# A change to a kernel

A Trainium2 kernel in raw Bass. Each change is traced through the code before it is run; then its result is given, and at the end why.

## The inputs

From the reference program:

~~~python
D_MODEL = 1024
BATCH = 1
SEQ = 512
DEPTH = 2
DEC_BATCH = 8
DEC_SEQ = 4
PAST_LEN = 1024
PAGE_SIZE = 128
HEAD_DIM = 64
R_HEADS = 4
R_WIDTH = R_HEADS * HEAD_DIM
R_DECAY_LORA = 32
R_AAA_LORA = 32
R_GATE_LORA = 64
R_PROJ = 3 * R_WIDTH + R_DECAY_LORA + R_AAA_LORA + R_GATE_LORA
R_SPLITS = [R_WIDTH, 2 * R_WIDTH, 3 * R_WIDTH, 3 * R_WIDTH + R_DECAY_LORA,
            3 * R_WIDTH + R_DECAY_LORA + R_AAA_LORA]
R_GN_EPS = 64e-5
S_Q_HEADS = 8
S_KV_HEADS = 2
S_GROUP = S_Q_HEADS // S_KV_HEADS
S_WIDTH = S_Q_HEADS * HEAD_DIM
S_KV_WIDTH = S_KV_HEADS * HEAD_DIM
S_PROJ = S_WIDTH + 2 * S_KV_WIDTH
WINDOW = 128
ATTN_BLOCK = 128
REL_BUCKETS = 32
REL_MAX_EXACT = 16
REL_MAX_DIST = 128
NEG_INF = -1e30
G_HEADS = 4
G_WIDTH = G_HEADS * HEAD_DIM
G_CONV = 4
G_CHUNK = 64
G_PROJ = 4 * G_WIDTH + 2 * G_HEADS
G_NORM_EPS = 1e-6
MIX_WIDTH = R_WIDTH + S_WIDTH + G_WIDTH
PROJ_DIM = R_PROJ + S_PROJ + G_PROJ
D_FF = 2816
LN_EPS = 1e-5
DN_ALPHA = (2 * DEPTH) ** 0.25
~~~

The reference program's inputs, by name, type and shape:

~~~text
x_prompt: float32 [1, 512, 1024]
x_sample: float32 [8, 4, 1024]
state_rwkv: float32 [2, 8, 4, 64, 64]
state_rwkv_shift: float32 [2, 8, 896]
cache_swa_k: float32 [2, 8, 128, 2, 64]
cache_swa_v: float32 [2, 8, 128, 2, 64]
state_gdn: float32 [2, 8, 4, 64, 64]
state_gdn_conv: float32 [2, 8, 3, 768]
ffn1_w_in: float32 [2, 1024, 5632]
ffn1_w_out: float32 [2, 2816, 1024]
ln1_g: float32 [2, 1024]
ln1_b: float32 [2, 1024]
w_in: float32 [2, 1024, 2696]
rwkv_mu: float32 [2, 896]
rwkv_w0: float32 [2, 256]
rwkv_w_up: float32 [2, 32, 256]
rwkv_a0: float32 [2, 256]
rwkv_a_up: float32 [2, 32, 256]
rwkv_g_up: float32 [2, 64, 256]
rwkv_k_k: float32 [2, 256]
rwkv_k_a: float32 [2, 256]
rwkv_r_k: float32 [2, 4, 64]
rwkv_gn_g: float32 [2, 256]
rwkv_gn_b: float32 [2, 256]
swa_sinks: float32 [2, 8]
rel_table: float32 [32, 8]
gdn_conv_w: float32 [2, 4, 768]
gdn_a_log: float32 [2, 4]
gdn_dt_bias: float32 [2, 4]
gdn_norm_g: float32 [2, 64]
w_out: float32 [2, 1024, 1024]
ln2_g: float32 [2, 1024]
ln2_b: float32 [2, 1024]
ffn2_w_in: float32 [2, 1024, 5632]
ffn2_w_out: float32 [2, 2816, 1024]
ln3_g: float32 [2, 1024]
ln3_b: float32 [2, 1024]
~~~

## The kernel

This version passes the check below. Parts that the changes do not touch are left out, as marked.

~~~python
from contextlib import ExitStack
import numpy as np
import concourse.bass as bass
from concourse import mybir
F32 = mybir.dt.float32
F32R = mybir.dt.float32r
ALU = mybir.AluOpType
ACT = mybir.ActivationFunctionType
AX = mybir.AxisListType
P = 128
D_MODEL, SEQ, DEPTH, DEC_BATCH, DEC_SEQ = 1024, 512, 2, 8, 4
HD = 64
HEADS = 4
R_PROJ, S_PROJ, G_PROJ = 896, 768, 1032
PROJ = R_PROJ + S_PROJ + G_PROJ
D_FF = 2816
# ... lines 17 to 21 left out
KC = D_MODEL // P
FC = D_FF // P
PC = (PROJ + P - 1) // P
LAST_W = PROJ - (PC - 1) * P
# ... lines 26 to 28 left out
N_FFN_IN, N_FFN_OUT = 2 * FC, 3 * KC
BASE_F1I = 0
BASE_F1O = BASE_F1I + N_FFN_IN
BASE_PJ = BASE_F1O + N_FFN_OUT
BASE_WO = BASE_PJ + PC
BASE_F2I = BASE_WO + KC
# ... lines 35 to 57 left out
def constants():
# ... lines 59 to 70 left out
    incl, strict, after = j <= t, j < t, j > t
# ... lines 72 to 90 left out
    for pair in range(2):
        for f in range(P):
            sel[2 * pair + f // HD, pair, f] = 1
# ... lines 94 to 107 left out
M_CST = M_PROJ + PC * NT
# ... lines 109 to 127 left out
M_WORK = 2 * FC * NT
M_FREE = M_WORK + 8 * NT
assert M_FREE + 8 + 6 * P <= ARENA
assert INV_W + 3 * INV_B <= 6 * NT and P <= 8 * 2 * P + 2 * NKEY_S
assert M_TAIL <= M_WORK
START = {"mm_done": 2, "wl_done": 2, "h_done": 2, "z_done": 2, "sq_summed": 2, "z_summed": 1, "xl_done": KC,
         "proj_e": 2, "proj_d": 2}
# ... lines 135 to 141 stand in the diff
    return {e: k + 1 for k, e in enumerate(events)}
INV_PE = in_order([("turned",)]
                  + [e for li in range(1, len(LEVELS)) for e in
                     [("low", li, 0), ("low", li, 1)] + ([("low_s",)] if li == 1 else [("next_s",)] if li == 2 else [])
                     + [(name, li, g) for name in ("t", "v") for g in range(2)]]
                  + [("corner", 0), ("corner", 1), ("side", 0), ("side", 1)])
INV_V = in_order([("start",)]
# ... lines 149 to 153 left out
PER_LAYER.update({"a_in": 2, "a_ln": 8, "a_mm": 2, "a_t": 2, "attn": 5, "attn_h": 5, "attn_l": 5, "attn_out": 32,
# ... lines 155 to 161 left out
                  "lw": 4, "m0_t": 2, "m_next": 16, "neg_max": 5, "newton_end": 8, "par_in": 576, "prep": 4,
# ... lines 163 to 169 left out
def trunk(nc, A, O, layers=DEPTH):
    with ExitStack() as ctx:
# ... lines 172 to 184 left out
        hh = shared.enter_context(nc.sbuf_tensor("hh", [P, FC, NT], F32R))
        hl = shared.enter_context(nc.sbuf_tensor("hl", [P, FC, NT], F32R))
        work = shared.enter_context(nc.sbuf_tensor("work", [P, 8, NT], F32))
        shared.close()
        ar = sb("ar", [P, ARENA])
        s1, s2, nmu, rstd = (work[:, 4 + k, :] for k in range(4))
# ... lines 191 to 195 left out
        def chunk(t, c):
            return t[:, bass.ds(c, 1), 0:NT].rearrange("p a n -> p (a n)")
        LN_SLOT = (0, DEPTH + 1, 2 * DEPTH + 1)
        def affine(k, slot, c):
            return lnp[:, k:k + 1, bass.ds(slot, 1), bass.ds(c, 1)].rearrange("p k a c -> p (k a c)")
        def affine_cols(slot):
            return lnp[:, :, bass.ds(slot, 1), :].rearrange("p k a c -> p (a c) k")
        def col(b, k, n=1):
            return ps[:, b + 1, NH + k:NH + k + n]
        sems, counted = {}, {}
        def sem(name):
            if name not in sems:
                sems[name] = ctx.enter_context(nc.semaphore(name))
            return sems[name]
        def tick(name, by=1):
            counted[name] = counted.get(name, 0) + by
            return sem(name), by
        def at(lay, name, k):
            return lay * PER_LAYER.get(name, 1000) + START.get(name, 0) + k
        def last(lay, name):
            return at(lay, name, counted[name])
        passed = sem("passed")
# ... lines 218 to 225 left out
        w_proj = A["w_in"].rearrange("l (k p) n -> p l k n", p=P)
# ... lines 227 to 229 left out
        proj = ar[:, M_PROJ:M_PROJ + PC * NT].rearrange("p (c n) -> p c n", c=PC)
# ... lines 231 to 313 left out
        def _(sp):
            sp.dma_start(keep[:, :], A["consts"][:, 0:C_KEEP]).then_inc(x_in[0], 16)
            for i in range(TILES):
                sp.dma_start(xin[:, i, :], A["x_prompt"][:, i * P:(i + 1) * P, :].rearrange("b p d -> (b p) d")).then_inc(x_in[min(i, 2)], 16)
            sp.dma_start(xin_s, A["x_sample"].rearrange("b t d -> (b t) d")).then_inc(x_in[2], 16)
            def load(lay, g, u, src):
                sp.wait_ge(sem("wl_done"), at(lay, "wl_done", g + u - 1))
                sp.dma_start(raw[u % 2][:, 0:src.shape[1], 0:src.shape[2]], src).then_inc(raw_in[u % 2], 16)
            def columns(w, lay, blocks, col, width=P):
                return w[:, bass.ds(lay, 1), blocks[0]:blocks[1], bass.ds(col, width)].rearrange("p l k n -> p (l k) n")
            def ffn_weights(lay, n, base):
                with sp.Fori(0, FC) as f:
                    for u, half in enumerate((0, D_FF)):
                        load(lay, base + f * 2, u, columns(w_ffn_in[n], lay, (0, KC), f * P + half))
                with sp.Fori(0, KC // 2) as d:
                    for u in range(6):
                        b0 = sum(G_OUT_BLOCKS[:u % 3])
                        load(lay, base + N_FFN_IN + d * 6, u,
                             columns(w_ffn_out[n], lay, (b0, b0 + G_OUT_BLOCKS[u % 3]), d * (2 * P) + u // 3 * P))
            def one_layer(lay):
                ffn_weights(lay, 0, BASE_F1I)
                for u in range(2):
                    load(lay, BASE_PJ, u, columns(w_proj, lay, (0, KC), u * P))
                sp.wait_ge(sem("mm_done"), at(lay, "mm_done", BASE_PJ))
                sp.sem_inc(passed, 1)
                for u in range(2):
                    load(lay, BASE_PJ + 2, u, columns(w_proj, lay, (0, KC), (2 + u) * P))
# ... lines 341 to 346 stand in the diff
                for h in range(8):
                    get(bias_p[:, h, :], bass.AP(bias_rows.tensor, h * P * ROW + P - 1, [[ROW - 1, P], [1, 2 * P]]))
                get(ar[:, M_BIAS + 8 * 2 * P:M_PAR], bias_samp)
                get(par("sinks"), A["swa_sinks"][bass.ds(lay, 1), :].broadcast_to([P, 8]))
                get(par("sinks_s"), sink_samp[bass.ds(lay, 1), :, :].rearrange("a p j -> (a p) j"))
                get(shift_rows, A["state_rwkv_shift"][bass.ds(lay, 1), :, :].rearrange("a b n -> (a b) n"))
                get(conv_rows, A["state_gdn_conv"][bass.ds(lay, 1), :, :, :].rearrange("a b r n -> (a b r) n"))
# ... lines 354 to 358 left out
                    get(par("lora")[o:o + n, :], A[name][bass.ds(lay, 1), :, :].rearrange("a k n -> (a k) n"))
                for name in ("a0", "k_k", "k_a", "gn_g", "gn_b"):
                    get(par(name), A["rwkv_" + name][bass.ds(lay, 1), :].rearrange("a (c p) -> p (a c)", p=P), True)
                for c in range(2):
                    get(par("r_k")[:, c:c + 1], A["rwkv_r_k"][bass.ds(lay, 1), 2 * c:2 * c + 2, :].rearrange("a h (d x) -> (a h d) x", x=1), True)
                    get(par("norm_g")[64 * c:64 * c + 64, :], A["gdn_norm_g"][bass.ds(lay, 1), :].rearrange("a (d x) -> (a d) x", x=1), True)
                for j in range(4):
# ... lines 366 to 372 stand in the diff
                load(lay, BASE_PJ + PC - 2, 1, columns(w_proj, lay, (0, KC), (PC - 1) * P, LAST_W))
                for u in range(2):
                    load(lay, BASE_WO, u, columns(w_mix, lay, (0, KC), u * P))
                def put(dst, src, name="states_out"):
                    sp.dma_start(dst, src).then_inc(*tick(name, 16))
                def out(name, lay):
# ... lines 379 to 383 left out
                sp.wait_ge(sem("tail_s"), at(lay, "tail_s", 4))
# ... lines 385 to 392 left out
                sp.wait_ge(sem("vt_copied"), at(lay, "vt_copied", 2))
                put(out("p_swa_k", lay).rearrange("a b w j d -> (a b w) (j d)"), ko, "attn_out")
                put(out("p_swa_v", lay).rearrange("a b w j d -> (a b w) (j d)"), vt[:, TILES - 1, :], "attn_out")
                for q in range(4):
                    gd, c = q // 2, q % 2
                    ov = overlays(gd)
                    sp.wait_ge(sem("gram_masked"), at(lay, "gram_masked", 10 * (q + 1)))
                    sp.sem_inc(passed, 1)
                    sp.wait_ge(sem("tok_copied"), at(lay, "tok_copied", 5 * (q + 1)))
                    dst = (ov["s0"] if gd else ov["sl"]).rearrange("p (b n) -> p b n", b=DEC_BATCH)
                    for hp in range(2):
                        src = A["state_gdn" if gd else "state_rwkv"][bass.ds(lay, 1), :, 2 * c + hp, :, :].rearrange("a b m n -> m (a b) n")
                        sp.dma_start(dst[64 * hp:64 * hp + 64], src).then_inc(*tick("state_in", 16))
                    name = "gdn" if gd else "rwkv"
                    if gd:
                        sp.wait_ge(sem("gd_state"), at(lay, "gd_state", c + 1))
                    else:
                        sp.wait_ge(sem("state_ready"), at(lay, "state_ready", 2 * (q + 1)))
# ... lines 411 to 418 left out
                with sp.Fori(1, KC // 2) as c:
                    for u in range(2):
                        load(lay, BASE_WO + c * 2, u, columns(w_mix, lay, (0, KC), c * (2 * P) + u * P))
                ffn_weights(lay, 1, BASE_F2I)
            with sp.Fori(0, layers) as lay:
                one_layer(lay)
            sp.wait_ge(io_low, 2 * TILES + 2)
            sp.dma_start(O["y_prompt"].rearrange("b (i p) d -> p (b i) d", p=P), xin).then_inc(y_out, 16)
            sp.dma_start(O["y_sample"].rearrange("b t d -> (b t) d"), xin_s).then_inc(y_out, 16)
            sp.wait_ge(y_out, 32)
            sp.wait_ge(sem("states_out"), layers * PER_LAYER.get("states_out", 0))
            sp.wait_ge(sem("attn_out"), layers * PER_LAYER.get("attn_out", 0))
            sp.wait_ge(sem("state_out"), layers * PER_LAYER.get("state_out", 0))
        @block.tensor
        def _(pe):
            pe.sem_inc(sem("mm_done"), START["mm_done"])
# ... lines 435 to 448 left out
            def granule(lay, g, u, nblocks, hi, lo, k0, bank, first, last, split_from=None):
                pe.wait_ge(sem("wl_done"), at(lay, "wl_done", g + u + 1))
                for k in range(nblocks):
                    if split_from is not None:
                        pe.wait_ge(sem("xl_done"), at(lay, "xl_done", split_from + k + 1))
                    for n, (w, a) in enumerate(((wh, hi), (wh, lo), (wl, hi))):
                        for h in range(2):
                            n1 = a.shape[2] if h else NH
                            ins = pe.matmul(ps[:, bank + h, 0:n1 - h * NH], w[u % 2][:, k, :], a[:, k0 + k, h * NH:n1],
                                            start=(first and k == 0 and n == 0), stop=(last and k == nblocks - 1 and n == 2))
                ins.then_inc(sem("mm_done"), 1)
            def ffn(lay, ph, base):
                m = 2 * ph
                pe.wait_ge(sem("h_done"), at(lay, "h_done", ph * FC))
                pe.wait_ge(sem("z_done"), at(lay, "z_done", m * KC - 1))
                pe.sem_inc(passed, 1)
# ... lines 465 to 467 left out
                pe.wait_ge(sem("ln_stat"), at(lay, "ln_stat", 5 * m + 2))
                pe.sem_inc(passed, 1)
                for u in range(2, 4):
                    granule(lay, base, u, KC, xh, xl, 0, 2 * u, True, True)
                with pe.Fori(1, FC // 2) as i:
                    for u in range(2):
                        pe.wait_ge(sem("h_done"), at(lay, "h_done", ph * FC + i * 2 + u - 1))
                        granule(lay, base + i * 4, 2 * u, KC, xh, xl, 0, 4 * u, True, True)
                        granule(lay, base + i * 4, 2 * u + 1, KC, xh, xl, 0, 4 * u + 2, True, True)
                pe.wait_ge(sem("h_done"), at(lay, "h_done", (ph + 1) * FC - 1))
                pe.sem_inc(passed, 1)
                for u in range(6):
                    if u < 3:
                        pe.wait_ge(sem("hl_done"), at(lay, "hl_done", ph * FC + sum(G_OUT_BLOCKS[:u + 1])))
                        pe.sem_inc(passed, 1)
                    granule(lay, base + N_FFN_IN, u, G_OUT_BLOCKS[u % 3], hh, hl, sum(G_OUT_BLOCKS[:u % 3]),
                            2 * (u // 3), u % 3 == 0, u % 3 == 2)
                with pe.Fori(1, KC // 2) as d:
                    for u in range(6):
                        if u % 3 == 0:
                            pe.wait_ge(sem("z_done"), at(lay, "z_done", 2 * ph * KC + d * 2 + u // 3 - 1))
                        granule(lay, base + N_FFN_IN + d * 6, u, G_OUT_BLOCKS[u % 3], hh, hl, sum(G_OUT_BLOCKS[:u % 3]),
                                2 * (u // 3), u % 3 == 0, u % 3 == 2)
            def norm_sums(lay, m):
                pe.wait_ge(sem("z_summed"), at(lay, "z_summed", m * KC))
                pe.wait_ge(sem("sq_summed"), at(lay, "sq_summed", m * KC))
                pe.sem_inc(passed, 1)
# ... lines 495 to 497 left out
                ins.then_inc(sem("stats"), 1)
            def one_layer(lay):
                ffn(lay, 0, BASE_F1I)
                pe.wait_ge(sem("z_done"), at(lay, "z_done", KC - 1))
                pe.sem_inc(passed, 1)
                granule(lay, BASE_PJ, 0, KC, xh, xl, 0, 0, True, True, split_from=0)
                norm_sums(lay, 1)
                granule(lay, BASE_PJ, 1, KC, xh, xl, 0, 2, True, True)
                with pe.Fori(1, PC // 2) as c:
                    for u in range(2):
                        pe.wait_ge(sem("proj_e"), at(lay, "proj_e", c * 2 + u - 1))
                        granule(lay, BASE_PJ + c * 2, u, KC, xh, xl, 0, 2 * u, True, True)
                pe.wait_ge(sem("proj_d"), at(lay, "proj_d", PC))
                def mm(dst, lhsT, rhs, start=True, stop=True, **kw):
                    return pe.matmul(dst, lhsT, rhs, start=start, stop=stop, **kw)
                pe.wait_ge(sem("par_in"), at(lay, "par_in", PER_LAYER["par_in"]))
                pe.sem_inc(passed, 1)
# ... lines 515 to 519 left out
                for n, ch in enumerate(tails):
# ... lines 521 to 587 left out
                def token_major(q, srcs):
                    for n, i in enumerate(range(5)):
# ... lines 590 to 597 left out
                def prep_rwkv(q):
# ... lines 599 to 602 left out
                    if q:
                        pe.wait_ge(sem("head_l"), at(lay, "head_l", q))
                        pe.sem_inc(passed, 1)
# ... lines 606 to 628 left out
                def prep_gdn(q):
# ... lines 630 to 632 left out
                    pe.sem_inc(passed, 1)
# ... lines 634 to 661 left out
                def grams(q, gd):
                    lhs = (K_,) if gd else (BT, KT_)
                    for m in range(2 * TILES + 2):
# ... lines 665 to 671 left out
                        else:
                            pe.wait_ge(sem("gram_masked"), at(lay, "gram_masked", 10 * q + m - 3))
                            pe.sem_inc(passed, 1)
                        pr = slice(64 * hp, 64 * hp + 64)
                        for n, a in enumerate(lhs):
                            ins = mm(ps[0:w, bank, 2 * n * w:2 * (n + 1) * w], U[pr, a, o:o + w], U[pr, 0:2, o:o + w])
                        ins.then_inc(*tick("gram"))
                def inverse(q):
                    def v_done(*e):
                        pe.wait_ge(sem("inv_v"), at(lay, "inv_v", q * N_INV_V + INV_V[e]))
                        pe.sem_inc(passed, 1)
                    def a_done(*e):
                        pe.wait_ge(sem("inv_a"), at(lay, "inv_a", q * N_INV_A + INV_A[e]))
                        pe.sem_inc(passed, 1)
# ... lines 686 to 732 left out
                def recurrence(q, gd):
# ... lines 734 to 739 left out
                    for i in range(TILES):
# ... lines 741 to 762 left out
                        if i >= 2:
                            pe.wait_ge(sem("cy_copied"), at(lay, "cy_copied", 4 * q + i - 1))
                            pe.sem_inc(passed, 1)
# ... lines 766 to 774 left out
                def samples(q, gd):
# ... lines 776 to 780 left out
                    pe.sem_inc(passed, 1)
                    if not gd:
# ... lines 783 to 787 left out
                        pe.sem_inc(passed, 1)
# ... lines 789 to 794 left out
                    pe.sem_inc(passed, 1)
                    pe.wait_ge(sem("cx_copied"), at(lay, "cx_copied", 4 * q + 4))
                    pe.sem_inc(passed, 1)
# ... lines 798 to 804 left out
                    pe.sem_inc(passed, 1)
# ... lines 806 to 809 left out
                    pe.sem_inc(passed, 1)
                    pe.wait_ge(sem("cy_copied"), at(lay, "cy_copied", 4 * q + 4))
                    pe.sem_inc(passed, 1)
# ... lines 813 to 823 left out
                    pe.sem_inc(passed, 1)
# ... lines 825 to 837 left out
                    if not gd:
                        pe.wait_ge(sem("m_next"), at(lay, "m_next", 4 * (q + 1)))
                        pe.sem_inc(passed, 1)
# ... lines 841 to 857 left out
                pe.wait_ge(sem("head_l"), at(lay, "head_l", 4))
                pe.sem_inc(passed, 1)
                with pe.Fori(0, KC // 2) as c:
                    for u in range(2):
                        pe.wait_ge(sem("z_done"), at(lay, "z_done", KC + c * 2 + u - 1))
                        granule(lay, BASE_WO + c * 2, u, KC, xh, xl, 0, 2 * u, True, True)
                ffn(lay, 1, BASE_F2I)
# ... lines 865 to 871 stand in the diff
                ins.then_inc(io_tr, 1)
            pe.wait_ge(io_low, TILES + 2)
            for c in range(KC):
                ins = pe.transpose(ps[0:NSAMP, c // 4, c % 4 * P:(c % 4 + 1) * P], x[:, c, SEQ:NT], ident)
            ins.then_inc(io_tr, 1)
        @block.scalar
        def _(act):
            act.sem_inc(sem("proj_d"), START["proj_d"])
# ... lines 880 to 898 left out
            def split(lay, g, u):
                n = g + u
                act.wait_ge(raw_in[u % 2], lay * (NG // 2 * 16) + g * 8 + (u // 2) * 16 + 16)
                act.wait_ge(sem("mm_done"), at(lay, "mm_done", n - 1))
                act.activation(wh[u % 2][:, :, :], raw[u % 2][:, :, :], ACT.Copy).then_inc(sem("wh_done"), 1)
            def stats(lay, m):
                act.wait_ge(sem("ln_stat"), at(lay, "ln_stat", 5 * m + 1))
                act.activation(s1, nmu, ACT.Square).then_inc(sem("ln_root"), 1)
                act.wait_ge(sem("ln_stat"), at(lay, "ln_stat", 5 * m + 2))
# ... lines 908 to 918 stand in the diff
                    split(lay, base + i * 4, 2 * u + 2)
                    act.wait_ge(sem("mm_done"), at(lay, "mm_done", g + 1))
                    act.activation(cols[:, u, 0:2], col(4 * u, 0, 2), ACT.Copy)
                    act.activation(cols[:, u, 4:5], col(4 * u, 1), ACT.Copy, scale=0.25).then_inc(sem("col_sc"), 1)
                    if first:
                        stats(lay, 2 * ph)
                    act.wait_ge(sem("gate_n"), at(lay, "gate_n", f))
                    act.activation(work[:, u, :], work[:, u, :], ACT.Identity, bias=cols[:, u, 4:5]).then_inc(sem("gate_b"), 1)
                    act.wait_ge(sem("gate_b"), at(lay, "gate_b", f))
                    act.activation(work[:, 2 + u, :], work[:, u, :], ACT.Tanh, scale=2.0).then_inc(sem("tanh_done"), 1)
                    split(lay, base + i * 4, 2 * u + 3)
                    act.wait_ge(sem("mm_done"), at(lay, "mm_done", g + 2))
                    act.activation(cols[:, u, 2:4], col(4 * u + 2, 0, 2), ACT.Copy).then_inc(sem("col_sc"), 1)
                    act.wait_ge(sem("h_done"), at(lay, "h_done", f))
# ... lines 933 to 943 stand in the diff
                def out_pair(d, tail):
                    for u in range(6):
                        if not (tail and u >= 4):
                            split(lay, base + N_FFN_IN + d * 6, u + 2)
                        if u % 3 == 2:
                            squares(lay, 2 * ph, d * 2, u // 3)
                            z_high(lay, 2 * ph, lay + (LN_SLOT[1] if ph == 0 else 1), d * 2 + u // 3)
                with act.Fori(0, KC // 2 - 1) as d:
                    out_pair(d, False)
                out_pair(KC // 2 - 1, last)
            def g_cols(lay, n, slot):
                act.wait_ge(sem("lnp_in"), 16 * LN_DMAS)
                act.activation(xh[:, :, NT:NX], affine_cols(slot), ACT.Copy).then_inc(sem("cols_h"), 1)
            def squares(lay, n, c, u):
                act.wait_ge(sem("z_done"), at(lay, "z_done", n * KC + c + u + 1))
                act.wait_ge(sem("sq_summed"), at(lay, "sq_summed", n * KC + c + u - 1))
                act.activation(work[:, 2 + u, :], chunk(x, c + u), ACT.Square).then_inc(sem("sq_done"), 1)
            def z_high(lay, n, slot, c):
                act.activation(chunk(xh, c), chunk(x, c), ACT.Copy, scale=affine(0, slot, c)).then_inc(sem("xh_done"), 1)
            def one_layer(lay):
                split(lay, BASE_F1I, 0)
                split(lay, BASE_F1I, 1)
                ffn(lay, 0, BASE_F1I)
                def proj_chunk(c, u, first=False):
                    g = c * 2 + u + 1
                    split(lay, BASE_PJ + c * 2, u + 2)
                    act.wait_ge(sem("mm_done"), at(lay, "mm_done", BASE_PJ + g))
                    act.activation(cols[:, u, 0:2], col(2 * u, 0, 2), ACT.Copy).then_inc(sem("proj_c"), 1)
                    if first:
                        stats(lay, 1)
                    act.wait_ge(sem("proj_n"), at(lay, "proj_n", g))
# ... lines 975 to 985 stand in the diff
                    return act.activation(dst, src, fn, **kw)
                def rsqrt(dst, src):
                    go(dst, src, ACT.Ln).then_inc(*tick("a_ln"))
                    act.wait_ge(sem("a_ln"), last(lay, "a_ln"))
                    go(dst, dst, ACT.Exp, scale=-0.5).then_inc(*tick("rs_exp"))
                act.wait_ge(sem("rows_t"), at(lay, "rows_t", 1))
                go(xe[:, :, :, 0:3], ps[:, 7, 0:144].rearrange("p (c b r) -> p c b r", c=6, b=DEC_BATCH)).then_inc(*tick("rows_s"))
                go(par("shift"), ps[:, 7, 144:200]).then_inc(*tick("rows_s"))
                act.wait_ge(sem("proj_d"), at(lay, "proj_d", PC))
# ... lines 995 to 1005 left out
                for n in range(TILES):
                    k0 = 0 if n else P
                    act.wait_ge(sem("neg_max"), at(lay, "neg_max", n + 1))
                    for h in range(8):
                        go(att[:, h, k0:], att[:, h, k0:], ACT.Exp, bias=nmx[:, h:h + 1], accum_out=den[:, h:h + 1])
# ... lines 1011 to 1018 left out
                for j in range(2):
                    go(att_s[:, j, :], att_s[:, j, :], ACT.Exp, bias=nmx[:, j:j + 1], accum_out=den[:, j:j + 1])
# ... lines 1021 to 1062 left out
                def prep_gdn(q):
                    c = q - 2
                    for n, a in enumerate((Q_, K_, BV)):
# ... lines 1066 to 1152 left out
                    if q:
                        act.wait_ge(sem("state_out"), at(lay, "state_out", 64 * q))
                    (prep_rwkv if q < 2 else prep_gdn)(q)
                    inverse(q)
                    recurrence(q, q >= 2)
                    samples(q, q >= 2)
                    head_norm(q, q >= 2)
# ... lines 1160 to 1179 stand in the diff
            act.wait_ge(io_tr, 2 * TILES + 3)
            act.activation(xin_s, ps[0:NSAMP, 0:2, :].rearrange("p a n -> p (a n)"), ACT.Copy).then_inc(io_low, 1)
        @block.vector
        def _(dve):
            dve.sem_inc(sem("wl_done"), START["wl_done"])
            dve.sem_inc(sem("h_done"), START["h_done"])
            dve.sem_inc(sem("z_done"), START["z_done"])
            dve.sem_inc(sem("proj_e"), START["proj_e"])
# ... lines 1188 to 1199 left out
            def split(lay, g, u):
                dve.wait_ge(sem("wh_done"), at(lay, "wh_done", g + u + 1))
                dve.wait_ge(sem("mm_done"), at(lay, "mm_done", g + u - 1))
                dve.tensor_tensor(wl[u % 2][:, :, :], raw[u % 2][:, :, :], wh[u % 2][:, :, :].bitcast(F32),
                                  ALU.subtract).then_inc(sem("wl_done"), 1)
            def stats(lay, m):
                dve.wait_ge(sem("stats"), at(lay, "stats", m + 1))
                dve.tensor_scalar(halves(nmu), bank2(4), -1.0, None, ALU.mult).then_inc(sem("ln_stat"), 1)
                dve.wait_ge(sem("ln_root"), at(lay, "ln_root", 3 * m + 1))
                dve.scalar_tensor_tensor(out=halves(rstd), in0=bank2(6), scalar=LN_EPS, in1=halves(s1), op0=ALU.add,
                                         op1=ALU.subtract).then_inc(sem("ln_stat"), 1)
            def newton_ln(lay, m):
                y, t = s2, s1
                dve.wait_ge(sem("ln_root"), at(lay, "ln_root", 3 * m + 3))
                dve.wait_ge(sem("ln_stat"), at(lay, "ln_stat", 5 * m + 2))
                dve.tensor_tensor(t, rstd, y, ALU.mult).then_inc(sem("ln_stat"), 1)
                dve.wait_ge(sem("ln_stat"), at(lay, "ln_stat", 5 * m + 3))
                dve.scalar_tensor_tensor(out=t, in0=t, scalar=-0.5, in1=y, op0=ALU.mult, op1=ALU.mult).then_inc(sem("ln_stat"), 1)
# ... lines 1218 to 1231 stand in the diff
                    if first:
                        stats(lay, 2 * ph)
                        dve.wait_ge(sem("ln_stat"), at(lay, "ln_stat", 5 * 2 * ph + 1))
                    dve.scalar_tensor_tensor(out=halves(work[:, u, :]), in0=halves(nmu), scalar=cols[:, u, 0:1], in1=bank2(4 * u),
                                             op0=ALU.mult, op1=ALU.add).then_inc(sem("ffn_steps"), 1)
                    if first:
                        newton_ln(lay, 2 * ph)
                    dve.wait_ge(sem("ffn_steps"), at(lay, "ffn_steps", 4 * f - 3))
                    dve.scalar_tensor_tensor(out=work[:, u, :], in0=work[:, u, :], scalar=0.25, in1=rstd,
                                             op0=ALU.mult, op1=ALU.mult).then_inc(sem("gate_n"), 1)
                    split(lay, base + i * 4, 2 * u + 3)
                    up = work[:, 4 + u, :]
                    dve.wait_ge(sem("col_sc"), at(lay, "col_sc", 2 * f))
                    dve.scalar_tensor_tensor(out=halves(up), in0=halves(nmu), scalar=cols[:, u, 2:3], in1=bank2(4 * u + 2),
                                             op0=ALU.mult, op1=ALU.add).then_inc(sem("ffn_steps"), 1)
                    dve.wait_ge(sem("tanh_done"), at(lay, "tanh_done", f))
                    dve.scalar_tensor_tensor(out=work[:, u, :], in0=work[:, 2 + u, :], scalar=1.0, in1=work[:, u, :],
                                             op0=ALU.add, op1=ALU.mult).then_inc(sem("ffn_steps"), 1)
                    dve.wait_ge(sem("ffn_steps"), at(lay, "ffn_steps", 4 * f - 2))
                    dve.tensor_tensor(up, up, rstd, ALU.mult).then_inc(sem("ffn_steps"), 1)
                    dve.wait_ge(sem("ffn_steps"), at(lay, "ffn_steps", 4 * f - 1))
# ... lines 1253 to 1258 stand in the diff
                for u in range(2):
# ... lines 1260 to 1267 stand in the diff
                g_cols(lay, 2 * ph, lay + (LN_SLOT[1] if ph == 0 else 1))
                def out_pair(d, tail):
                    for u in range(6):
                        if not (tail and u >= 4):
                            split(lay, base + N_FFN_IN + d * 6, u + 2)
                        if u % 3 == 2:
                            residual(lay, 2 * ph, d * 2, u // 3, base + N_FFN_IN + d * 6 + u + 1, 2 * ph)
                            z_low(lay, 2 * ph, lay + (LN_SLOT[1] if ph == 0 else 1), d * 2 + u // 3)
                with dve.Fori(0, KC // 2 - 1) as d:
                    out_pair(d, False)
                out_pair(KC // 2 - 1, last)
            def g_cols(lay, n, slot):
                dve.wait_ge(sem("cols_h"), at(lay, "cols_h", n + 1))
# ... lines 1281 to 1287 stand in the diff
                dve.wait_ge(sem("xh_done"), at(lay, "xh_done", n * KC + c + 1))
                dve.scalar_tensor_tensor(out=chunk(xl, c), in0=chunk(x, c), scalar=affine(0, slot, c), in1=chunk(xh, c).bitcast(F32),
                                         op0=ALU.mult, op1=ALU.subtract).then_inc(sem("xl_done"), 1)
            def one_layer(lay):
                split(lay, BASE_F1I, 0)
                split(lay, BASE_F1I, 1)
                ffn(lay, 0, BASE_F1I)
                def proj_chunk(c, u, first=False):
                    g = c * 2 + u + 1
                    split(lay, BASE_PJ + c * 2, u + 2)
                    dve.wait_ge(sem("proj_c"), at(lay, "proj_c", g))
                    if first:
                        stats(lay, 1)
                        dve.wait_ge(sem("ln_stat"), at(lay, "ln_stat", 5 + 1))
                    dve.scalar_tensor_tensor(out=halves(work[:, u, :]), in0=halves(nmu), scalar=cols[:, u, 0:1], in1=bank2(2 * u),
                                             op0=ALU.mult, op1=ALU.add).then_inc(sem("proj_e"), 1)
                    if first:
                        newton_ln(lay, 1)
                    dve.wait_ge(sem("proj_e"), at(lay, "proj_e", g))
                    dve.wait_ge(sem("proj_d"), at(lay, "proj_d", g - 2))
                    dve.tensor_tensor(work[:, 2 + u, :], work[:, u, :], rstd, ALU.mult).then_inc(sem("proj_n"), 1)
                for u in range(2):
                    proj_chunk(0, u, u == 0)
# ... lines 1311 to 1317 stand in the diff
                def tt(out, a, b, op):
                    return dve.tensor_tensor(out, a, b, op)
                def ts(out, a, x1, x2, o1, o2):
                    return dve.tensor_scalar(out, a, x1, None, o1) if o2 is None else dve.tensor_scalar(out, a, x1, x2, o1, o2)
                def stt(out, a, x, b, o1, o2):
                    return dve.scalar_tensor_tensor(out=out, in0=a, scalar=x, in1=b, op0=o1, op1=o2)
                def newton(y, v, t):
                    dve.wait_ge(sem("rs_exp"), at(lay, "rs_exp", counted.get("newton_end", 0) + 1))
# ... lines 1326 to 1473 left out
                def prep_gdn(q):
# ... lines 1475 to 1478 left out
                    for s in range(4):
                        for j, a in enumerate(parts):
# ... lines 1481 to 1491 left out
                    for n, a in enumerate(parts):
# ... lines 1493 to 1645 left out
                    tt(xl[:, ch, 0:NT], y, xh[:, ch, 0:NT].bitcast(F32), ALU.subtract).then_inc(*tick("head_l"))
                for q in range(4):
                    if q:
                        dve.wait_ge(sem("state_out"), at(lay, "state_out", 64 * q))
                    (prep_rwkv if q < 2 else prep_gdn)(q)
                    grams(q, q >= 2)
                    inverse(q)
# ... lines 1653 to 1672 stand in the diff
            pool.wait_ge(sem("tab_zero"), 1)
            pool.dma_start(tab[0:32, :], A["rel_table"]).then_inc(sem("tab_in"), 16)
            pool.dma_start(onehot, A["consts"][0:33, C_MIX:C_ALL]).then_inc(sem("tab_in"), 16)
            pool.memset(lnp[:, 0, 0, :], 1.0).then_inc(sem("ln_first"), 1)
            pool.memset(lnp[:, 1, 0, :], 0.0).then_inc(sem("ln_first"), 1)
            pool.memset(s1, 0.0).then_inc(sem("z_summed"), START["z_summed"])
            pool.memset(s2, (1.0 - LN_EPS) * KC).then_inc(sem("sq_summed"), START["sq_summed"])
            def after_granules(n):
                pool.wait_ge(sem("mm_done"), START["mm_done"] + n)
            for n, (slot, k) in enumerate(((slot, k) for slot in (1, 2, 3) for k in range(2))):
                after_granules(2 + n)
                first = (1, LN_SLOT[1], LN_SLOT[2])[slot % 3]
                pool.dma_start(lnp[:, k, first:first + DEPTH, :].rearrange("p l c -> p (l c)"),
                               A[f"ln{slot}_{'gb'[k]}"].rearrange("l (c p) -> p (l c)", p=P),
# ... lines 1687 to 1703 left out
            def sums(lay, n):
                if n != 1:
                    pool.wait_ge(sem("h_done"), at(lay, "h_done", (n // 2 + 1) * FC))
                    pool.sem_inc(passed, 1)
                pool.memset(s1, 0.0).then_inc(*tick("sums_zero"))
                pool.memset(s2, 0.0).then_inc(*tick("sums_zero"))
                pool.wait_ge(sem("sums_zero"), at(lay, "sums_zero", 2 * n + 2))
                pool.sem_inc(passed, 1)
                with pool.Fori(0, KC // 2) as d:
                    for u in range(2):
                        pool.wait_ge(sem("z_done"), at(lay, "z_done", n * KC + d * 2 + u + 1))
                        pool.wait_ge(sem("z_summed"), at(lay, "z_summed", n * KC + d * 2 + u))
                        pool.tensor_tensor(s1, s1, chunk(x, d * 2 + u), ALU.add).then_inc(sem("z_summed"), 1)
                        pool.wait_ge(sem("sq_done"), at(lay, "sq_done", n * KC + d * 2 + u + 1))
                        pool.wait_ge(sem("sq_summed"), at(lay, "sq_summed", n * KC + d * 2 + u))
                        pool.tensor_tensor(s2, s2, work[:, 2 + u, :], ALU.add).then_inc(sem("sq_summed"), 1)
            def one_layer(lay):
                sums(lay, 0)
                pool.wait_ge(sem("proj_d"), at(lay, "proj_d", PC))
                pool.sem_inc(passed, 1)
                pool.memset(qm, 0.0).then_inc(*tick("qm_zero"))
                pool.wait_ge(sem("head_l"), at(lay, "head_l", 4))
                pool.sem_inc(passed, 1)
                pool.wait_ge(sem("state_out"), at(lay, "state_out", 64 * 4))
                pool.sem_inc(passed, 1)
                sums(lay, 1)
                sums(lay, 2)
            with pool.Fori(0, layers) as lay:
                one_layer(lay)
        assert all(PER_LAYER[name] == n for name, n in counted.items())
# ... lines 1734 to 1759 left out
~~~

## The check

Each version is built for the chip and then run in the instruction-level simulator with its race detector on. The run must end, and the outputs must be finite and agree with the reference within bounds. A version can fail by a data race, a semaphore race, a deadlock, NaN or inf, wrong values, a read of memory that it has not written, or a refusal by the build. The simulator fills memory that was never written with NaN and refuses most reads of bytes that still belong to an earlier tile. The race detector takes semaphore waits and drains, with what follows from them, as order. Queue order serves between TensorE's matmuls and transposes, except in the row-tile case below; on another engine it does not order a compute instruction's write after an earlier compute instruction's read, whatever the distance. It also counts as data races, when nothing orders them, two engines on one PSUM bank and 32-partition quadrant, reads included; two matmuls from different row tiles of one tiling mode into one bank and quadrant; and two Pool instructions in which different Q7 cores both read or both write the same 16 partitions, the cores being counted from each operand's start partition. A wait on an engine's compute instruction covers its earlier compute instructions. Most reads of SBUF or PSUM bytes last written under another tensor's name are refused, padding included.

## Change 1, to the kernel above

~~~diff
--- before.py
+++ after.py
@@ -135,7 +135,7 @@
 PER_LAYER = {"wh_done": NG, "wl_done": NG, "mm_done": NG, "col_sc": 4 * FC, "ffn_steps": 8 * FC, "gate_n": 2 * FC, "gate_b": 2 * FC,
              "tanh_done": 2 * FC, "h_done": 2 * FC,
              "hh_done": 2 * FC, "hl_done": 2 * FC, "z_done": 3 * KC, "sq_done": 3 * KC,
-             "z_summed": 3 * KC, "sq_summed": 3 * KC, "sums_zero": 6, "stats": 3, "ln_stat": 15, "ln_root": 9,"cols_h": 3, "re_sub": 3 * KC, "re_mul": 3 * KC, "re_aff": 3 * KC,
+             "z_summed": 3 * KC, "sq_summed": 3 * KC, "sums_zero": 6, "stats": 3, "ln_stat": 15, "ln_root": 9,"cols_h": 3, "fresh": 9 * KC,
              "xh_done": 3 * KC, "xl_done": 3 * KC, "proj_c": PC, "proj_e": PC, "proj_n": PC, "proj_d": PC}
 LN_DMAS = 6
 def in_order(events):
@@ -341,6 +341,9 @@
                 sp.wait_ge(sem("bias_out"), 16 * (8 + 16 * DEPTH + 16))
                 def get(dst, src, slow=False):
                     sp.dma_start(dst, src, allow_slow_non_contiguous=slow).then_inc(*tick("par_in", 16))
+                    for u, n in enumerate((16, 34)):
+                        if counted["par_in"] == 16 * n:
+                            load(lay, BASE_PJ + 4, u, columns(w_proj, lay, (0, KC), (4 + u) * P))
                 def row(name, lay):
                     return A[name][bass.ds(lay, 1), :].rearrange("a n -> (a n)")
                 get(ar[:, M_CST:M_CST + C_MIX - C_KEEP], A["consts"][:, C_KEEP:C_MIX])
@@ -366,7 +369,7 @@
                     get(par("conv_w")[:, j * 6:j * 6 + 6], A["gdn_conv_w"][bass.ds(lay, 1), j, :].rearrange("a (c p) -> p (a c)", p=P), True)
                 get(par("a_log"), A["gdn_a_log"][bass.ds(lay, 1), :].broadcast_to([P, 4]))
                 get(par("dt_bias"), A["gdn_dt_bias"][bass.ds(lay, 1), :].broadcast_to([P, 4]))
-                with sp.Fori(2, PC // 2 - 1) as c:
+                with sp.Fori(3, PC // 2 - 1) as c:
                     for u in range(2):
                         load(lay, BASE_PJ + c * 2, u, columns(w_proj, lay, (0, KC), c * (2 * P) + u * P))
                 load(lay, BASE_PJ + PC - 2, 0, columns(w_proj, lay, (0, KC), (PC - 2) * P))
@@ -865,7 +868,7 @@
             with pe.Fori(0, layers) as lay:
                 one_layer(lay)
             norm_sums(layers, 0)
-            pe.wait_ge(sem("re_aff"), at(layers, "re_aff", KC))
+            pe.wait_ge(sem("fresh"), at(layers, "fresh", 3 * KC))
             for i in range(TILES):
                 for c in range(KC):
                     ins = pe.transpose(ps[:, 2 * i + c // 4, c % 4 * P:(c % 4 + 1) * P], x[:, c, i * P:(i + 1) * P], ident)
@@ -908,11 +911,7 @@
                 act.activation(s2, rstd, ACT.Ln).then_inc(sem("ln_root"), 1)
                 act.wait_ge(sem("ln_root"), at(lay, "ln_root", 3 * m + 2))
                 act.activation(s2, s2, ACT.Exp, scale=-0.5).then_inc(sem("ln_root"), 1)
-            def refresh(lay, m, slot, c):
-                act.wait_ge(sem("re_mul"), at(lay, "re_mul", m * KC + c + 1))
-                act.activation(chunk(x, c), chunk(x, c), ACT.Identity, bias=affine(1, slot, c)).then_inc(sem("re_aff"), 1)
             def ffn(lay, ph, base, last=False):
-                slot = lay + LN_SLOT[2 * ph]
                 def pair(i, u, first=False):
                     f = ph * FC + i * 2 + u + 1
                     g = base + i * 4 + 2 * u
@@ -933,11 +932,7 @@
                     act.activation(chunk(hh, i * 2 + u), work[:, 2 + u, :], ACT.Copy).then_inc(sem("hh_done"), 1)
                 for u in range(2):
                     pair(0, u, u == 0)
-                with act.Fori(1, KC + 1) as i:
-                    for u in range(2):
-                        pair(i, u)
-                    refresh(lay, 2 * ph, slot, i - 1)
-                with act.Fori(KC + 1, FC // 2) as i:
+                with act.Fori(1, FC // 2) as i:
                     for u in range(2):
                         pair(i, u)
                 g_cols(lay, 2 * ph, lay + (LN_SLOT[1] if ph == 0 else 1))
@@ -975,11 +970,7 @@
                     act.activation(chunk(proj, c * 2 + u), work[:, 2 + u, :], ACT.Identity, bias=cols[:, u, 1:2]).then_inc(sem("proj_d"), 1)
                 for u in range(2):
                     proj_chunk(0, u, u == 0)
-                with act.Fori(1, KC + 1) as c:
-                    for u in range(2):
-                        proj_chunk(c, u)
-                    refresh(lay, 1, lay + LN_SLOT[1], c - 1)
-                with act.Fori(KC + 1, PC // 2) as c:
+                with act.Fori(1, PC // 2) as c:
                     for u in range(2):
                         proj_chunk(c, u)
                 def go(dst, src, fn=ACT.Copy, **kw):
@@ -1160,20 +1151,25 @@
                 act.wait_ge(sem("state_out"), at(lay, "state_out", 64 * 4))
                 act.wait_ge(sem("states_out"), at(lay, "states_out", PER_LAYER.get("states_out", 0)))
                 act.wait_ge(sem("head_l"), at(lay, "head_l", 4))
-                with act.Fori(0, KC // 2) as c:
+                with act.Fori(0, KC // 2 - 1) as c:
                     for u in range(2):
                         split(lay, BASE_WO + c * 2, u + 2)
                         squares(lay, 1, c * 2, u)
+                split(lay, BASE_WO + KC - 2, 2)
+                squares(lay, 1, KC - 2, 0)
                 act.wait_ge(sem("mm_done"), at(lay, "mm_done", BASE_F2I))
+                act.sem_inc(passed, 1)
                 g_cols(lay, 1, lay + LN_SLOT[2])
-                for c in range(KC):
+                for c in range(KC - 1):
                     z_high(lay, 1, lay + LN_SLOT[2], c)
+                    if c == 2:
+                        squares(lay, 1, KC - 2, 1)
+                z_high(lay, 1, lay + LN_SLOT[2], KC - 1)
+                split(lay, BASE_WO + KC - 2, 3)
                 ffn(lay, 1, BASE_F2I, True)
             with act.Fori(0, layers) as lay:
                 one_layer(lay)
             stats(layers, 0)
-            for c in range(KC):
-                refresh(layers, 0, layers, c)
             for i in range(TILES):
                 act.wait_ge(io_tr, TILES + 3 + i)
                 act.activation(xin[:, i, :], ps[:, 2 * i:2 * i + 2, :].rearrange("p a n -> p (a n)"), ACT.Copy).then_inc(io_low, 1)
@@ -1218,14 +1214,20 @@
                 dve.wait_ge(sem("ln_stat"), at(lay, "ln_stat", 5 * m + 4))
                 dve.scalar_tensor_tensor(out=rstd, in0=t, scalar=1.5, in1=y, op0=ALU.add, op1=ALU.mult).then_inc(sem("ln_stat"), 1)
                 dve.wait_ge(sem("ln_stat"), at(lay, "ln_stat", 5 * m + 5))
-            def refresh(lay, m, slot, c):
-                dve.tensor_tensor(chunk(x, c), chunk(x, c), nmu, ALU.add).then_inc(sem("re_sub"), 1)
-                dve.wait_ge(sem("re_sub"), at(lay, "re_sub", m * KC + c + 1))
-                dve.scalar_tensor_tensor(out=chunk(x, c), in0=chunk(x, c), scalar=affine(0, slot, c), in1=rstd,
-                                         op0=ALU.mult, op1=ALU.mult).then_inc(sem("re_mul"), 1)
+            def refresh(lay, m, slot, c, step):
+                k = 3 * (m * KC + c) + step
+                if step:
+                    dve.wait_ge(sem("fresh"), at(lay, "fresh", k))
+                if step == 0:
+                    dve.tensor_tensor(chunk(x, c), chunk(x, c), nmu, ALU.add).then_inc(sem("fresh"), 1)
+                elif step == 1:
+                    dve.scalar_tensor_tensor(out=chunk(x, c), in0=chunk(x, c), scalar=affine(0, slot, c), in1=rstd,
+                                             op0=ALU.mult, op1=ALU.mult).then_inc(sem("fresh"), 1)
+                else:
+                    dve.tensor_scalar(chunk(x, c), chunk(x, c), affine(1, slot, c), None, ALU.add).then_inc(sem("fresh"), 1)
             def ffn(lay, ph, base, last=False):
                 slot = lay + LN_SLOT[2 * ph]
-                def pair(i, u, first=False):
+                def pair(i, u, first=False, fresh=None):
                     f = ph * FC + i * 2 + u + 1
                     split(lay, base + i * 4, 2 * u + 2)
                     dve.wait_ge(sem("col_sc"), at(lay, "col_sc", 2 * f - 1))
@@ -1253,6 +1255,9 @@
                     dve.wait_ge(sem("ffn_steps"), at(lay, "ffn_steps", 4 * f - 0))
                     dve.scalar_tensor_tensor(out=work[:, 2 + u, :], in0=up, scalar=cols[:, u, 3:4], in1=work[:, u, :],
                                              op0=ALU.add, op1=ALU.mult).then_inc(sem("h_done"), 1)
+                    if fresh is not None:
+                        for step in ((0,) if u == 0 else (1, 2)):
+                            refresh(lay, 2 * ph, slot, fresh, step)
                     dve.wait_ge(sem("hh_done"), at(lay, "hh_done", f))
                     dve.tensor_tensor(chunk(hl, i * 2 + u), work[:, 2 + u, :], chunk(hh, i * 2 + u).bitcast(F32),
                                       ALU.subtract).then_inc(sem("hl_done"), 1)
@@ -1260,8 +1265,7 @@
                     pair(0, u, u == 0)
                 with dve.Fori(1, KC + 1) as i:
                     for u in range(2):
-                        pair(i, u)
-                    refresh(lay, 2 * ph, slot, i - 1)
+                        pair(i, u, fresh=i - 1)
                 with dve.Fori(KC + 1, FC // 2) as i:
                     for u in range(2):
                         pair(i, u)
@@ -1281,7 +1285,7 @@
                 dve.tensor_tensor(xl[:, :, NT:NX], affine_cols(slot), xh[:, :, NT:NX].bitcast(F32), ALU.subtract)
             def residual(lay, n, c, u, g, m):
                 dve.wait_ge(sem("mm_done"), at(lay, "mm_done", g))
-                dve.wait_ge(sem("re_aff"), at(lay, "re_aff", m * KC + c + u + 1))
+                dve.wait_ge(sem("fresh"), at(lay, "fresh", 3 * (m * KC + c + u + 1)))
                 dve.scalar_tensor_tensor(out=halves(chunk(x, c + u)), in0=halves(chunk(x, c + u)), scalar=ALPHA, in1=bank2(2 * u),
                                          op0=ALU.mult, op1=ALU.add).then_inc(sem("z_done"), 1)
             def z_low(lay, n, slot, c):
@@ -1311,7 +1315,8 @@
                 with dve.Fori(1, KC + 1) as c:
                     for u in range(2):
                         proj_chunk(c, u)
-                    refresh(lay, 1, lay + LN_SLOT[1], c - 1)
+                    for step in range(3):
+                        refresh(lay, 1, lay + LN_SLOT[1], c - 1, step)
                 with dve.Fori(KC + 1, PC // 2) as c:
                     for u in range(2):
                         proj_chunk(c, u)
@@ -1653,20 +1658,25 @@
                     recurrence(q, q >= 2)
                     samples(q, q >= 2)
                     head_norm(q, q >= 2)
-                with dve.Fori(0, KC // 2) as c:
+                with dve.Fori(0, KC // 2 - 1) as c:
                     for u in range(2):
                         split(lay, BASE_WO + c * 2, u + 2)
                         residual(lay, 1, c * 2, u, BASE_WO + c * 2 + u + 1, 1)
+                split(lay, BASE_WO + KC - 2, 2)
+                for u in range(2):
+                    residual(lay, 1, KC - 2, u, BASE_WO + KC - 2 + u + 1, 1)
                 g_cols(lay, 1, lay + LN_SLOT[2])
                 for c in range(KC):
                     z_low(lay, 1, lay + LN_SLOT[2], c)
+                split(lay, BASE_WO + KC - 2, 3)
                 ffn(lay, 1, BASE_F2I, True)
             with dve.Fori(0, layers) as lay:
                 one_layer(lay)
             stats(layers, 0)
             newton_ln(layers, 0)
             for c in range(KC):
-                refresh(layers, 0, layers, c)
+                for step in range(3):
+                    refresh(layers, 0, layers, c, step)
         @block.gpsimd
         def _(pool):
             pool.memset(tab, -1e30).then_inc(sem("tab_zero"), 1)
~~~

### Trace

1. Hunks in order.
   - PER_LAYER: `re_sub`, `re_mul` and `re_aff` go; `fresh` comes at 9*KC = 72.
   - SP `get`: loads of PJ granules 4 and 5 (`raw`, `raw_in`) move in among the parameter DMAs; the later loop starts at 3.
   - PE end: waits on `fresh` instead of `re_aff`.
   - ACT: `refresh` and its `slot` go; loops in ffn and proj merge.
   - ACT after the heads: the WO loop ends one trip early, one square moves among the `z_high` calls, F2I split 1 moves after them. The final refresh goes.
   - DVE: `refresh` gets three steps on x, nmu, rstd and lnp. Pair takes `fresh`; residual waits on `fresh`; proj, WO and the final part follow.

2. Does the count of `fresh` fit? START has no entry, so `at` gives lay*72 + k. With m = 0, 1, 2, each over eight chunks and three steps, a layer adds exactly 72. In ffn `with dve.Fori(1, KC + 1) as i` gives i-1 = 0..7; u=0 runs step 0 and u=1 runs steps 1 and 2. For chunk 0, m 0: step 0 raises 1; step 1 waits 1 and raises 2; step 2 waits 2 and raises 3. Chunk 4 starts at 12, chunk 7 ends at 24. With m=2 the values run 49 to 72. The final part runs 145 to 168, and PE waits `at(layers, "fresh", 3 * KC)` = 168. All increments come from DVE in one sequence, so a wait at 3(c+1) names the end of chunk c. Counts close.

3. Can steps on one chunk race? Step 1 waits for step 0 and step 2 for step 1, which matters because the Trainium skill's VectorE page says the DRAIN does not make a same-engine read-after-write safe. The next touch of x is `residual`, which waits `3 * (m * KC + c + u + 1)`, chunk c+u finished. The hl work between steps 0 and 1 touches work, hh and hl only. Closed.

4. Does step 0 overwrite x while others still read? ACT squares raise `sq_done`, Pool then sums; PE `norm_sums` waits both sums and raises `stats`, which DVE waits before step 0. ACT `z_high` raises `xh_done`, waited in `z_low`. DVE's own `z_low` reads of x raise `xl_done`, which PE awaits before granule 0; `mm_done` then returns through ACT's `col_sc` or `proj_c`. Closed at all three m.

5. When do nmu and rstd get rewritten? DVE `stats` follows residuals that waited for `fresh` of every chunk, so every read in steps 0 and 1 has completed. Queue order is not needed.

6. Who writes `affine(1, slot, c)` before DVE reads it now? Slot 0 comes from the Pool memset of `lnp[:, 1, 0, :]`, before Pool's memset that raises `z_summed`. PE `norm_sums` waits that, and DVE waits `stats`; a wait on Pool's later memset covers the earlier one. Other slots are DMAs: ACT `g_cols` waits `16 * LN_DMAS` and raises `cols_h`, waited by DVE. Final slot 2 lies in the ln3 range 1..2. The operand is a [P, 1] fp32 pointer scalar, legal on VectorE, all operands start at partition 0, and the in-place pattern is identical for source and destination.

7. What did ACT's removed `re_mul` waits also order? In proj, ACT writes `cols[:, u, 0:2]` for chunk g+2 after its own read of `cols[:, u, 1:2]` for chunk g. ACT queue order does not serve. But ACT's `proj_c` increment for g+1 comes after that read, DVE waits `proj_c` g+1 before `proj_n` g+1, and ACT waits that `proj_n` before the write. Closed without `re_mul`. In ffn, PE waits `h_done` for f-2 before refilling the banks, and ACT waits `mm_done` before rewriting cols[:, u, 0:4], so DVE's reads are over. ACT's tanh write of work[:, 2+u] waits `gate_n`, which comes after DVE's hl subtraction two pairs earlier.

8. Does ACT `g_cols` in ffn now run ahead of PE reads of xh? The last pair has i=10, u=1: g = base+42, and it waits `mm_done` for base+44, all of N_FFN_IN = 44. PE is finished with xh. `slot` in ACT's ffn has no remaining user, since `g_cols` and `z_high` form theirs inline.

9. SP loads. `counted["par_in"]` reaches 16*16 and 16*34 once each, as PER_LAYER gives 576 = 36 DMAs. Granule 4 goes to raw[0], 5 to raw[1]; the Fori(3, 10) covers 6 to 19, and 20 and 21 follow. None is skipped or doubled. Load 4 waits `wl_done` at BASE_PJ+3 past START, so granule 2's split is complete; that split waited ACT's `wh_done`, so both readers of raw[0] are done. Load 5 needs granule 3. `raw_in` stays in the order ACT counts it, as BASE_PJ = 68 is even.

10. Can SP hang inside the gets? Split 2 and 3 need loads 2 and 3, issued before, and PE granules 0 and 1. No printed projection step waits `par_in` before `proj_d` reaches PC; PE's `par_in` wait follows it. Formerly all 36 gets preceded load 4, so projection has no need of later ones. Closed.

11. WO rearrangement. ACT and DVE loops c = 0..2 split granules 2 to 7. Then `split(lay, BASE_WO + KC - 2, 2)` is 8 = F2I granule 0, and `..., 3` is 9 = F2I granule 1. Sets agree on both engines and in order. DVE's residuals for chunks 6 and 7 wait `mm_done` BASE_WO+7 and +8.
    PE granule 7 needs wl 7, issued in c=2, and z for chunk 5, also c=2. It does not need split 9. F2I granule 0 needs split 8, issued before the `z_low` calls. No circle there.

12. Does the moved square race or stall? ACT waits `mm_done` at BASE_F2I before `g_cols` and `z_high`, so PE has finished reading xh. Chunks 0..6 of x are covered by squares(6)'s wait on z_done; squares(7) waits the sixteenth z before `z_high` 7. Its wait on `sq_summed` KC+6 needs the square of chunk 5 only, already issued. DVE residual 7 precedes DVE `g_cols`, so it does not wait on ACT's later work. Pool gets `sq_done` 16 and completes the sums. Is `z_low` safe after its own residual? Each waits `xh_done` from ACT, which had waited z_done. Closed.

13. Late split 9: ACT issues it after `z_high` 7, DVE after `z_low` 7, waiting `wh_done`. `wl[1]` and `wh[1]` were last read by granule 7, awaited through mm_done. PE lines 465 to 467 are left out, so the place of F2I granule 1 is unseen; yet split 9 needs nothing from F2I granules, and ffn's first split needs only granule 0 done. The added `sem_inc(passed, 1)` is never awaited in the printed lines.

14. End: PE overwrites all banks with transposes after `fresh` 168. DVE's reads of the stats banks precede those increments, and the waits carried by DVE cover ACT's earlier column reads. x is final for every chunk.

15. No fault was found. The riskiest new access is the DVE step 2 reading lnp's beta and rewriting x across two pair bodies. On x it closes by `dve.wait_ge(sem("fresh"), at(lay, "fresh", k))` and the wait in `residual`; the beta read closes as in step 6. Remaining doubt lies in unseen lines and in how the builder handles the added register expressions. The forecast is a pass.

Verdict before the run: it passes the check (chance of passing: 87 in 100).

### Result

The version passed the check. It also gave the right result on a Trainium2 chip.

## Why change 1 passed

A near version deadlocked:

~~~text
DeadlockException: Deadlock detected!
simulate(): machine quiescent with 57 timeline(s) still parked — deadlock:
  core 0 I-11606: parked on SemWait { wait: SyncWait { sync_type: semaphore, id: 205, ant_name: Some("fresh"), wait_mode: sem_ge_imm, wait_value: Some(157), wait_reg: None }, receive_overhead_ns: 7 }
  core 0 I-11966: parked on SemWait { wait: SyncWait { sync_type: semaphore, id: 96, ant_name: Some("barrier_Pool_Activation_PE_DVE_SP_gather"), wait_mode: sem_ge_imm, wait_value: Some(4), wait_reg: None }, receive_overhead_ns: 8 }
[cut]
~~~

From that version to this one:

~~~diff
--- before.py
+++ after.py
@@ -1675,6 +1675,6 @@
             stats(layers, 0)
             newton_ln(layers, 0)
-            for step in range(3):
-                for c in range(KC):
+            for c in range(KC):
+                for step in range(3):
                     refresh(layers, 0, layers, c, step)
         @block.gpsimd
~~~

`fresh` is one running counter. Each wait in `refresh`, built from `k = 3 * (m * KC + c) + step`, assumes chunk-major order: all three steps of a chunk before the next chunk. That rule comes from the code. The closing loop keeps it with `for c in range(KC):` outside `for step in range(3):`. After two layers the count is 2 × 72 = 144. Chunk 0 goes to 145, 146 and 147, chunk 7 ends at 168, and each wait asks for exactly the count already reached.

The near version swaps the two loops. Step 0 on eight chunks raises `fresh` to 152. Step 1 then asks for 145, 148, 151 and 154 on chunks 0 to 3, all met, and brings the count to 156. Chunk 4 asks for 144 + 13 = 157, which is the message's `wait_value: Some(157)` on `fresh`. Only DVE increments `fresh`, and its next increment stands behind this wait, so it parks for ever. PE's wait at `at(layers, "fresh", 3 * KC)`, 168, could then never be met.

The low waits that did pass still covered step 0 of their own chunks: chunk 3 asks for 154, and its step 0 had brought the count to 148. The message pins the first blocked wait exactly.

The trace in hindsight. Step 2 decided it: it counted `fresh` chunk by chunk and put the final part at 145 to 168, the run that the near version breaks. Step 15 named step 2's beta read as riskiest; the near version shows the loop order was the tighter condition.

One false step: step 10, "Formerly all 36 gets preceded load 4, so projection has no need of later ones". The old order issued every get without waiting for a split, so it would have run even if splits 2 and 3 had needed the later gets. What carries step 10 is its sentence before, that no printed projection step waits `par_in` before `proj_d` reaches PC; the conclusion stands.

Step 13's "ffn's first split needs only granule 0 done" is right about PE granules; it leaves out that ACT's `split` also waits `raw_in[u % 2]` and DVE's also waits `wh_done`.

Step 13 met left-out PE lines and said so. Steps 4 and 6 rest on the same lines for ffn's `norm_sums` and xl waits, without saying so. The pass settles the doubt about unseen lines and register expressions for this run.

To carry over. When several semaphores are merged into one counter whose wait values encode a nesting order, run every loop that issues the increments, the closing one too, and compare each wait with the count reached just before it.
